# A change to a kernel

A Trainium2 kernel in Tile for eight cores. Each change is traced through the code before it is run; then its result is given, and at the end why.

## The inputs

From the reference program:

~~~python
D_MODEL = 1024
BATCH = 1
SEQ = 1024
DEPTH = 1
N_MIXERS = 3
NORM_EPS = 1e-6
POOL_WINDOWS = (2, 4, 8, 16)
POOL_GROUPS = len(POOL_WINDOWS)
POOL_CH = D_MODEL // POOL_GROUPS
SCONV_WIDTH = 3
SSM_EXPAND = 2
SSM_D_INNER = SSM_EXPAND * D_MODEL
SSM_HEAD_DIM = 64
SSM_HEADS = SSM_D_INNER // SSM_HEAD_DIM
SSM_GROUPS = 4
SSM_STATE = 128
SSM_CONV_WIDTH = 4
SSM_CHUNK = 128
SSM_CONV_DIM = SSM_D_INNER + 2 * SSM_GROUPS * SSM_STATE
SSM_IN_DIM = SSM_D_INNER + SSM_CONV_DIM + SSM_HEADS
MOE_GROUPS = 4
MOE_EXPERTS_PER_GROUP = 8
MOE_EXPERTS = MOE_GROUPS * MOE_EXPERTS_PER_GROUP
MOE_TOP_K = 2
MOE_D_FF = 512
MOE_BLOCK = 128
N_POOL_LAYERS = len(range(0, DEPTH, N_MIXERS))
N_SCONV_LAYERS = len(range(1, DEPTH, N_MIXERS))
N_SSM_LAYERS = len(range(2, DEPTH, N_MIXERS))
kernel_name = "hybrid_pool_conv_ssd_hmoe"
~~~

The reference program's inputs, by name, type and shape, before any split over the cores:

~~~text
x: bfloat16 [1, 1024, 1024]
norm_mix: bfloat16 [1, 1024]
norm_ffn: bfloat16 [1, 1024]
norm_final: bfloat16 [1024]
pool_w: bfloat16 [1, 4, 256, 256]
pool_scale: bfloat16 [1, 1024]
sconv_in_w: bfloat16 [0, 1024, 3072]
sconv_taps: bfloat16 [0, 3, 1024]
sconv_out_w: bfloat16 [0, 1024, 1024]
ssm_in_w: bfloat16 [0, 1024, 5152]
ssm_conv_w: bfloat16 [0, 4, 3072]
ssm_conv_b: bfloat16 [0, 3072]
ssm_dt_bias: bfloat16 [0, 32]
ssm_a_log: bfloat16 [0, 32]
ssm_d: bfloat16 [0, 32]
ssm_norm_w: bfloat16 [0, 2048]
ssm_out_w: bfloat16 [0, 2048, 1024]
router_group_w: bfloat16 [1, 1024, 4]
router_group_b: bfloat16 [1, 4]
router_expert_w: bfloat16 [1, 1024, 32]
router_expert_b: bfloat16 [1, 32]
expert_w_gu: bfloat16 [1, 32, 1024, 1024]
expert_w_down: bfloat16 [1, 32, 512, 1024]
~~~

## The kernel

This version passes the check below.

~~~python
import numpy as np
from concourse import mybir
import concourse.bass as bass
from concourse.libnrt import CoreAddress, get_dma_mask_from_physical, logical_to_physical_core_id
BF = mybir.dt.bfloat16
F16 = mybir.dt.float16
F32 = mybir.dt.float32
I32 = mybir.dt.int32
AF = mybir.ActivationFunctionType
OP = mybir.AluOpType
AX = mybir.AxisListType
ALL = [list(range(8))]
EPS = 1e-6
WINDOWS = (2, 4, 8, 16)
CAP = 48
NT = 3
FW = 1032
def input_shard_spec():
    c = ("core_a", "core_b", "hbm")
    return {"expert_w_gu": (None, c, None, None), "expert_w_down": (None, c, None, None)}
def pool_tables():
    tab = np.zeros((8, 144, 4, 128), np.float32)
    for core in range(8):
        for g, win in enumerate(WINDOWS):
            for t in range(128):
                pos = core * 128 + t
                cnt = min(pos + 1, win)
                for s in range(t - win + 1, t + 1):
                    if pos - t + s < 0:
                        continue
                    tab[core, s if s >= 0 else 128 + 16 + s, g, t] += 1.0 / cnt
                tab[core, t, g, t] -= 1.0
    return tab.reshape(8, 144, 512)
def half_tables():
    p = np.arange(128)
    ident = np.eye(128)
    tri = (p[:, None] <= p[None, :]).astype(np.float64)
    iota = np.broadcast_to(p[None, :] + 1, (128, 128))
    block = (p[:, None] // 16 == np.arange(32)[None, :] // 4).astype(np.float64)
    return np.concatenate([ident, tri, iota, block], 1).astype(np.float16)
def kernel(tc, ins, outs):
    nc = tc.nc
    V, S, G, T, Y = nc.vector, nc.scalar, nc.gpsimd, nc.tensor, nc.sync
    x_in, wgu_in, wdn_in = ins["x"], ins["expert_w_gu"], ins["expert_w_down"]
    ptab = nc.inline_tensor(pool_tables(), name="ptab")
    htab = nc.inline_tensor(half_tables(), name="htab")
    with (
        tc.sbuf_pool(name="sb", bufs=1) as sb,
        tc.sbuf_pool(name="sb2", bufs=2) as sb2,
        tc.psum_pool(name="ps", bufs=4) as ps,
    ):
        turn = [0]
        def bank(tag=None):
            turn[0] += 1
            t = ps.tile([128, 512], F32, name="acc", tag=tag or ("pa", "pb")[turn[0] % 2])
            return t
        def small(name, shape, dt=F32, tag=None):
            return sb.tile([128] + shape, dt, name=name, tag=tag or name)
        xh, ones, phr = small("xh", [1024], BF), small("ones", [128], BF), small("phr", [2, 512], BF)
        V.memset(xh[:], 0.0)
        V.memset(ones[:], 1.0)
        V.memset(phr[:], 0.0)
        nhalf, zero = small("nhalf", [1]), small("zero", [512], BF)
        xhT = small("xhT", [8, 128], BF)
        hc, wr = small("hc", [416], F16), small("wr", [8, 36], BF)
        S.dma_start(out=hc[:], in_=htab[:, :])
        ident, tri, iota = hc[:, 0:128], hc[:, 128:256], hc[:, 256:384]
        block = hc[:, 384:416]
        S.dma_start(out=wr[:, :, 4:36], in_=ins["router_expert_w"][0].rearrange("(o p) e -> p o e", p=128))
        S.dma_start(out=wr[:, :, 0:4], in_=ins["router_group_w"][0].rearrange("(o p) e -> p o e", p=128))
        vt = sb.tile([24, 128], BF, name="vt")
        for k, nm in enumerate(("norm_mix", "pool_scale", "norm_ffn")):
            G.dma_start(out=vt[8 * k:8 * k + 8, :], in_=ins[nm][0].rearrange("(o p) -> o p", p=128))
        G.memset(nhalf[:], -0.5)
        G.memset(xhT[:], 0.0)
        G.memset(zero[:], 0.0)
        x, pw, pm = small("x", [1024], BF), small("pw", [4, 2, 256], BF), small("pm", [512])
        ph = sb.tile([16, 512], F32, name="ph")
        psB, nfB, nfinB = small("psB", [1024], BF), small("nfB", [1024], BF), small("nfinB", [1024], BF)
        bB = small("bB", [36], BF)
        loads = tc.manual_schedule(engines={mybir.EngineType.SP})
        loads.__enter__()
        pid = Y.partition_id()
        Y.dma_start(out=x[:], in_=x_in[0, bass.ds(pid * 128, 128), :])
        Y.dma_start(out=xh[0:16], in_=x_in[0, bass.ds((pid * 128 + 1008) % 1024, 16), :])
        Y.dma_start(out=pw[:], in_=ins["pool_w"][0].rearrange("g (o p) d -> p g o d", p=128))
        Y.dma_start(out=pm[:], in_=ptab[bass.ds(pid, 1), 0:128, :].rearrange("a p f -> (a p) f"))
        Y.dma_start(out=ph[:], in_=ptab[bass.ds(pid, 1), 128:144, :].rearrange("a p f -> (a p) f"))
        Y.dma_start(out=psB[:], in_=ins["pool_scale"][0:1, :].to_broadcast([128, 1024]))
        Y.dma_start(out=nfB[:], in_=ins["norm_ffn"][0:1, :].to_broadcast([128, 1024]))
        Y.dma_start(out=bB[:, 0:4], in_=ins["router_group_b"][0:1, :].to_broadcast([128, 4]))
        Y.dma_start(out=bB[:, 4:36], in_=ins["router_expert_b"][0:1, :].to_broadcast([128, 32]))
        gu = {}
        def load_gu(e, h, tag=None):
            t = small(f"gu{e}{h}", [4, 1024], BF, tag)
            for q in range(2):
                Y.dma_start(out=t[:, 2 * q:2 * q + 2, :], in_=wgu_in[0, e].rearrange("(o p) f -> p o f", p=128)
                            [:, 4 * h + 2 * q:4 * h + 2 * q + 2, :])
            gu[e, h] = t
        load_gu(0, 0)
        load_gu(0, 1)
        Y.dma_start(out=nfinB[:], in_=ins["norm_final"].rearrange("(a d) -> a d", a=1).to_broadcast([128, 1024]))
        load_gu(1, 0)
        load_gu(1, 1)
        load_gu(2, 0)
        loads.__exit__(None, None, None)
        def rstd_of(ssqs, name, n=128):
            ms = small(name + "_ms", [1])
            r = small(name, [1])
            V.tensor_scalar(ms[:n], ssqs[0][:n], 1.0 / 1024, EPS, OP.mult, OP.add)
            for s in ssqs[1:]:
                V.scalar_tensor_tensor(ms[:n], s[:n], 1.0 / 1024, ms[:n], OP.mult, OP.add)
            G.tensor_tensor(r[:n], ms[:n], nhalf[:n], OP.pow)
            return r
        junk, junk2, junkh = small("junk", [512], BF), small("junk2", [512], BF), sb.tile([16, 1024], BF, name="junkh")
        in_order = tc.manual_schedule(engines={mybir.EngineType.PE, mybir.EngineType.DVE, mybir.EngineType.Activation})
        in_order.__enter__()
        warm = bank()
        def keep_busy(n):
            for _ in range(n):
                T.matmul(warm[:, 0:128], ones[:], ones[:], start=True, stop=True)
        keep_busy(27)
        ssq1 = [small("ssq1a", [1]), small("ssq1b", [1])]
        ssqh = small("ssqh", [1])
        S.activation(junk[:], x[:, 0:512], AF.Square, accum_out=ssq1[0][:])
        V.scalar_tensor_tensor(junk2[:], x[:, 512:1024], 1.0, x[:, 512:1024], OP.mult, OP.mult, accum_out=ssq1[1][:])
        r1 = rstd_of(ssq1, "r1")
        S.activation(junkh[:], xh[0:16], AF.Square, accum_out=ssqh[0:16])
        xT = small("xT", [8, 128], BF)
        px = [bank(), bank(), bank()]
        for h in range(2):
            for o in range(4):
                c = 512 * h + 128 * o
                T.matmul(px[h][:, 128 * o:128 * o + 128], x[:, c:c + 128], ident, start=True, stop=True)
        for o in range(8):
            T.matmul(px[2][:, 16 * o:16 * o + 16], xh[0:16, 128 * o:128 * o + 128], ident[0:16, 0:16],
                     start=True, stop=True)
        V.tensor_copy(xT[:, 0:4, :].rearrange("p o t -> p (o t)"), px[0][:])
        S.copy(xT[:, 4:8, :].rearrange("p o t -> p (o t)"), px[1][:])
        rh = rstd_of([ssqh], "rh", 16)
        V.tensor_copy(xhT[:, :, 0:16], px[2][:, 0:128].rearrange("p (o t) -> p o t", o=8))
        pwT = small("pwT", [4, 2, 256], BF)
        def transpose_pw(g):
            pt = bank()
            for kd in range(2):
                for kc in range(2):
                    c = 256 * kd + 128 * kc
                    T.matmul(pt[:, c:c + 128], pw[:, g, kc, 128 * kd:128 * kd + 128], ident, start=True, stop=True)
            S.copy(pwT[:, g].rearrange("p k c -> p (k c)"), pt[:])
        transpose_pw(0)
        transpose_pw(1)
        pt = bank()
        T.matmul(pt[:, 0:24], vt[:], ident[0:24, 0:24], start=True, stop=True)
        vec = small("vec", [24])
        V.tensor_copy(vec[:], pt[:, 0:24])
        transpose_pw(2)
        transpose_pw(3)
        pmr = small("pmr", [2, 512], BF)
        V.tensor_scalar(pmr[:, 0], pm[:], r1[:], None, OP.mult)
        V.tensor_scalar(phr[0:16, 0], ph[:], rh[0:16], None, OP.mult)
        def col(k):
            return vec[:, 8 * k:8 * k + 8].unsqueeze(2).to_broadcast([128, 8, 36])
        w1f, wpf, w2f = small("w1f", [8, 36]), small("wpf", [8, 36]), small("w2f", [8, 36])
        w1, wp, w2 = small("w1", [2, 8, 36], BF), small("wp", [2, 8, 36], BF), small("w2", [2, 8, 36], BF)
        def split(src, t):
            V.tensor_copy(t[:, 0], src[:])
            V.tensor_tensor(t[:, 1], src[:], t[:, 0], OP.subtract)
        V.tensor_tensor(w1f[:], wr[:], col(2), OP.mult)
        V.tensor_tensor(wpf[:], w1f[:], col(1), OP.mult)
        split(wpf, wp)
        G.tensor_scalar(pm[:], pm[:], r1[:], None, OP.mult)
        G.tensor_tensor(pmr[:, 1], pm[:], pmr[:, 0], OP.subtract)
        G.tensor_scalar(ph[:], ph[:], rh[0:16], None, OP.mult)
        G.tensor_tensor(phr[0:16, 1], ph[:], phr[0:16, 0], OP.subtract)
        pp_ = [bank(), bank()]
        for h in range(2):
            for o in range(4):
                c, g = 512 * h + 128 * o, 2 * h + o // 2
                T.matmul(pp_[h][:, 128 * o:128 * o + 128], x[:, c:c + 128], pmr[:, 0, 128 * g:128 * g + 128],
                         start=True, stop=False)
                T.matmul(pp_[h][:, 128 * o:128 * o + 128], xh[:, c:c + 128], phr[:, 0, 128 * g:128 * g + 128],
                         start=False, stop=True)
        pTs, pws = small("pTs", [8, 128], BF), small("pws", [8, 256], BF)
        for o in range(8):
            S.mul(pTs[:, o, :], pp_[o // 4][:, 128 * (o % 4):128 * (o % 4) + 128], vec[:, o:o + 1])
        def scaled_pw(h):
            V.tensor_tensor(pws[:, 4 * h:4 * h + 4, :].rearrange("p (g o) d -> p g o d", o=2), pw[:, 2 * h:2 * h + 2],
                            psB[:, 512 * h:512 * h + 512].rearrange("p (g d) -> p g d", g=2).unsqueeze(2)
                            .to_broadcast([128, 2, 2, 256]), OP.mult)
        scaled_pw(0)
        scaled_pw(1)
        pt = bank()
        for o in range(8):
            g, kc = o // 2, o % 2
            for a, kd in ((0, 0), (0, 1), (1, 0), (1, 1)):
                T.matmul(pt[:, 36 * o:36 * o + 36], pwT[:, g, kd, 128 * kc:128 * kc + 128],
                         wp[:, a, 2 * g + kd, :], start=kd + a == 0, stop=kd + a == 2)
        V.tensor_tensor(w2f[:], pt[:, 0:288].rearrange("p (o e) -> p o e", o=8), col(0), OP.mult)
        split(w2f, w2)
        split(w1f, w1)
        x1p = [bank(), bank()]
        ssq2 = [small("ssq2a", [1]), small("ssq2b", [1])]
        def mix(h):
            for g in range(2):
                c = 512 * h + 256 * g
                T.matmul(x1p[h][:, 256 * g:256 * g + 256], ident, x[:, c:c + 256], start=True, stop=False)
                for k in range(2):
                    o = 4 * h + 2 * g + k
                    T.matmul(x1p[h][:, 256 * g:256 * g + 256], pTs[:, o, :], pws[:, o, :], start=False, stop=k == 1)
            S.activation(junk[:], x1p[h][:], AF.Square, accum_out=ssq2[h][:])
        mix(0)
        pz = bank()
        for b, lhs in enumerate((xT, xhT)):
            for g in range(4):
                c = 144 * b + 36 * g
                for k in range(2):
                    o = 2 * g + k
                    for a in range(2):
                        T.matmul(pz[:, c:c + 36], lhs[:, o, :], w2[:, a, o, :], start=k + a == 0, stop=k + a == 2)
        mix(1)
        z = small("z", [2, 2, 4, 36], BF)
        zf = z[:].rearrange("p a b g e -> p a (b g e)")
        V.tensor_copy(zf[:, 0], pz[:, 0:288])
        V.tensor_tensor(zf[:, 1], pz[:, 0:288], zf[:, 0], OP.subtract)
        x1n = small("x1n", [1024])
        V.tensor_tensor(x1n[:, 0:512], x1p[0][:], nfB[:, 0:512], OP.mult)
        V.tensor_tensor(x1n[:, 512:1024], x1p[1][:], nfB[:, 512:1024], OP.mult)
        r2 = rstd_of(ssq2, "r2")
        h2 = small("h2", [1024], BF)
        for h in range(2):
            S.mul(h2[:, 512 * h:512 * h + 512], x1n[:, 512 * h:512 * h + 512], r2[:])
        pl = bank()
        for o in range(8):
            for a in range(2):
                T.matmul(pl[:, 0:36], xT[:, o, :], w1[:, a, o, :], start=o + a == 0, stop=False)
        for a, c in ((0, 0), (1, 0), (0, 1)):
            for g in range(4):
                T.matmul(pl[:, 0:36], pmr[:, a, 128 * g:128 * g + 128], z[:, c, 0, g, :], start=False, stop=False)
                T.matmul(pl[:, 0:36], phr[:, a, 128 * g:128 * g + 128], z[:, c, 1, g, :],
                         start=False, stop=c == 1 and g == 3)
        keep_busy(28)
        lg = small("lg", [36])
        V.scalar_tensor_tensor(lg[:], pl[:, 0:36], r2[:], bB[:], OP.mult, OP.add)
        gmx = small("gmx", [1])
        V.tensor_reduce(gmx[:], lg[:, 0:4], AX.X, OP.max)
        oh = small("oh", [4])
        V.tensor_scalar(oh[:], lg[:, 0:4], gmx[:], None, OP.is_ge)
        ngm, eg, sg = small("ngm", [1]), small("eg", [4]), small("sg", [1])
        nm1, ex, den = small("nm1", [1]), small("ex", [8]), small("den", [1])
        G.tensor_scalar(ngm[:], gmx[:], -1.0, None, OP.mult)
        el, el8, top = small("el", [4, 8]), small("el8", [8]), small("top", [8])
        V.tensor_tensor(el[:], lg[:, 4:36].rearrange("p (g e) -> p g e", g=4),
                        oh[:].unsqueeze(2).to_broadcast([128, 4, 8]), OP.mult)
        V.tensor_reduce(el8[:], el[:].rearrange("p g e -> p e g"), AX.X, OP.add)
        V.max(top[:], el8[:])
        G.tensor_scalar(nm1[:], top[:, 0:1], -1.0, None, OP.mult)
        hf = small("hf", [2])
        V.tensor_reduce(hf[:], el8[:].rearrange("p (h e) -> p h e", h=2), AX.X, OP.max)
        use = small("use", [4, 2], BF)
        V.scalar_tensor_tensor(use[:], hf[:].unsqueeze(1).to_broadcast([128, 4, 2]), top[:, 1:2],
                               oh[:].unsqueeze(2).to_broadcast([128, 4, 2]), OP.is_ge, OP.mult)
        us = use[:].rearrange("p g h -> p (g h)")
        pq = bank()
        T.matmul(pq[:, 0:8], tri, us, start=True, stop=True)
        keep_busy(10)
        S.activation(eg[:], lg[:, 0:4], AF.Exp, bias=ngm[:], accum_out=sg[:])
        S.activation(ex[:], el8[:], AF.Exp, bias=nm1[:])
        q1 = small("q1", [8])
        V.tensor_tensor(q1[:], pq[:, 0:8], us, OP.mult)
        ohr = small("ohr", [NT, 8, 16], BF)
        ohf = [ohr[:, j].rearrange("p s a -> p (s a)") for j in range(NT)]
        def one_hot_rows(j):
            V.tensor_tensor(ohr[:, j], iota[:, 16 * j:16 * j + 16].unsqueeze(1).to_broadcast([128, 8, 16]),
                            q1[:].unsqueeze(2).to_broadcast([128, 8, 16]), OP.is_equal)
        one_hot_rows(0)
        one_hot_rows(1)
        one_hot_rows(2)
        V.scalar_tensor_tensor(ex[:], el8[:], top[:, 1:2], ex[:], OP.is_ge, OP.mult, accum_out=den[:])
        V.tensor_tensor(den[:], den[:], sg[:], OP.mult)
        V.reciprocal(den[:], den[:])
        g32 = small("g32", [4, 8], BF)
        V.scalar_tensor_tensor(g32[:], ex[:].unsqueeze(1).to_broadcast([128, 4, 8]), den[:],
                               oh[:].unsqueeze(2).to_broadcast([128, 4, 8]), OP.mult, OP.mult)
        in_order.__exit__(None, None, None)
        hs = small("hs", [NT, FW], BF, "gu21")
        rv = small("rv", [NT, FW], BF)
        G.memset(hs[:, :, 1028:FW], 0.0)
        gm = small("gm", [NT, 8, 4])
        for j in range(NT):
            pg = bank()
            T.matmul(pg[:, 0:32], ohf[j], g32[:].rearrange("p g e -> p (g e)"), start=True, stop=True)
            for h in range(2):
                pc = bank()
                T.matmul(pc[:], ohf[j], h2[:, 512 * h:512 * h + 512], start=True, stop=True)
                (S.copy if h else V.tensor_copy)(hs[:, j, 512 * h:512 * h + 512], pc[:])
            V.tensor_tensor(gm[:, j].rearrange("p s e -> p (s e)"), pg[:, 0:32], block, OP.mult)
            with nc.allow_low_precision("one nonzero term"):
                V.tensor_reduce(hs[:, j, 1024:1028], gm[:, j].rearrange("p s e -> p e s"), AX.X, OP.add)
        with tc.collective(replica_groups=ALL, shared_outs=[rv[:]], sems=NT) as cc:
            for j in range(NT):
                inc = cc.remote_dma_broadcast_einops(rv[:, j, :], hs[:, j, :], remote_sem=cc.sems[j],
                                                     rearrange="R (S a) d -> S (R a) d")
            for j in range(NT):
                cc.wait_inc(cc.sems[j], inc, acquire=[rv[:, j, :]])
        x1 = small("x1", [1024])
        for h in range(2):
            S.copy(x1[:, 512 * h:512 * h + 512], x1p[h][:])
        loads = tc.manual_schedule(engines={mybir.EngineType.SP})
        loads.__enter__()
        load_gu(2, 1)
        load_gu(3, 0)
        load_gu(3, 1)
        dn = [small(f"dn{h}", [4, 4, 512], BF) for h in range(2)]
        for h in range(2):
            for e in range(4):
                Y.dma_start(out=dn[h][:, e],
                            in_=wdn_in[0, e].rearrange("(k p) d -> p k d", p=128)[:, :, 512 * h:512 * h + 512])
        loads.__exit__(None, None, None)
        cmb = small("cmb", [NT, 128], BF)
        pcm = bank()
        for j in range(NT):
            T.matmul(pcm[:, 128 * j:128 * j + 128], ohf[j], ident, start=True, stop=True)
        S.copy(cmb[:].rearrange("p j t -> p (j t)"), pcm[:, 0:NT * 128])
        gate, mask = small("gate", [NT, 4]), small("mask", [NT, 4], BF)
        V.tensor_scalar(mask[:], rv[:, :, 1024:1028], 0.0, None, OP.is_gt)
        V.tensor_copy(gate[:], rv[:, :, 1024:1028])
        mf = mask[:].rearrange("p i e -> p (i e)")
        pgat = [bank("pa") for _ in range(4)]
        pgu = [bank("pb") for _ in range(3)]
        for b in range(4):
            (S.copy if b % 2 else V.tensor_copy)(pgat[b][:], zero[:])
        for b in range(3):
            (V.tensor_copy if b % 2 else S.copy)(pgu[b][:], zero[:])
        S.activation(junk[:, 0:1], zero[:, 0:1], AF.Silu)
        pp = bank("pb")
        T.matmul(pp[:, 0:4 * NT], tri, mf, start=True, stop=False)
        for i in range(NT - 1):
            T.matmul(pp[:, 4 * i + 4:4 * NT], ones[:],
                     mask[:, i:i + 1, :].to_broadcast([128, NT - 1 - i, 4]), start=False, stop=i == NT - 2)
        for i in range(NT):
            T.matmul(pp[:, 16:20], ones[:], mask[:, i, :], start=i == 0, stop=i == NT - 1)
        cnt = small("cnt", [4], I32)
        V.tensor_scalar(cnt[:], pp[:, 16:20], 8.0, 128.0, OP.max, OP.min)
        sl = small("sl", [NT, 4])
        V.tensor_tensor(sl[:].rearrange("p i e -> p (i e)"), pp[:, 0:4 * NT], mf, OP.mult)
        shape = []
        def load_shape(e):
            n = nc.values_load(cnt[0:1, e:e + 1], engines=[mybir.EngineType.PE], min_val=8, max_val=128,
                               skip_runtime_bounds_check_because="clamped to 8..128 when it was written")
            r = T.shape_register(e)
            T.move_shape([r], [[(1, n)]])
            shape.append(r)
        OHs, OHg = small("OHs", [NT, 4, 128], BF), small("OHg", [NT, 4, 128], BF)
        pgu.append(bank("pb"))
        S.copy(pgu[3][:], zero[:])
        M = small("M", [4, NT, 128], BF)
        act = small("act", [4, 4, 128], BF)
        def gather(e):
            load_shape(e)
            for i in range(NT):
                V.tensor_scalar(OHs[:, i, e, :], iota, sl[:, i, e:e + 1], None, OP.is_equal)
            hsel = sb2.tile([128, 8, 128], BF, name="hsel")
            for b in range(2):
                pb = pgat[2 * (e % 2) + b]
                for o in range(4):
                    for i in range(NT):
                        c = 128 * (4 * b + o)
                        T.matmul(pb[:, 128 * o:128 * o + 128].shape_from_register(shape[e]), rv[:, i, c:c + 128],
                                 OHs[:, i, e, :].shape_from_register(shape[e]), start=i == 0, stop=i == NT - 1)
                (S.copy if b else V.tensor_copy)(hsel[:, 4 * b:4 * b + 4, :].rearrange("p o s -> p (o s)"), pb[:])
            return hsel
        def gate_up(e, hsel):
            pg_, pu_ = pgu[2 * (e % 2):2 * (e % 2) + 2]
            for pb, f0 in ((pg_, 0), (pu_, 4)):
                for f in range(4):
                    for o in range(8):
                        T.matmul(pb[:, 128 * f:128 * f + 128].shape_from_register(shape[e]),
                                 gu[e, o // 4][:, o % 4, 128 * (f0 + f):128 * (f0 + f) + 128],
                                 hsel[:, o, :].shape_from_register(shape[e]), start=o == 0, stop=o == 7)
            sig = sb2.tile([128, 512], F32, name="sig")
            S.activation(sig[:], pg_[:], AF.Silu)
            V.tensor_tensor(act[:, e].rearrange("p k s -> p (k s)"), sig[:], pu_[:], OP.mult)
        hsel = gather(0)
        for e in range(4):
            nxt = gather(e + 1) if e < 3 else None
            gate_up(e, hsel)
            hsel = nxt
        for i in range(NT):
            for e in range(4):
                V.tensor_scalar(OHg[:, i, e, :], iota, sl[:, i, e:e + 1], gate[:, i, e:e + 1], OP.is_equal, OP.mult)
        for e in range(4):
            pM = bank()
            for i in range(NT):
                T.matmul(pM[:, 128 * i:128 * i + 128], OHg[:, i, e, :], ident, start=True, stop=True)
            (S.copy if e % 2 else V.tensor_copy)(M[:, e].rearrange("p j r -> p (j r)"), pM[:, 0:128 * NT])
        ev = [small(f"ev{h}", [8, 512], BF, f"gu0{h}") for h in range(2)]
        rall = small("rall", [8, 4], BF)
        G.memset(ev[0][:], 0.0)
        G.memset(ev[1][:], 0.0)
        G.memset(rall[:], 0.0)
        sbk = [small(f"sbk{h}", [NT, 512], BF, ("OHs", "pw")[h]) for h in range(2)]
        rb = [small(f"rb{h}", [NT, 512], BF, ("pwT", "pws")[h]) for h in range(2)]
        ysl = [[small(f"y{h}{e}", [512], BF) for e in range(4)] for h in range(2)]
        vs, ssq3, mine = [], [], []
        def down(h):
            for e in range(4):
                py = bank()
                for k in range(4):
                    T.matmul(py[:], act[:, e, k, :], dn[h][:, e, k, :], start=k == 0, stop=k == 3)
                (S.copy if e % 2 else V.tensor_copy)(ysl[h][e][:], py[:])
            for j in range(NT):
                po = bank()
                for e in range(4):
                    T.matmul(po[:], M[:, e, j, :], ysl[h][e][:], start=e == 0, stop=e == 3)
                (S.copy if j % 2 else V.tensor_copy)(sbk[h][:, j, :], po[:])
        def residual(h):
            pf = bank()
            for j in range(NT):
                T.matmul(pf[:], cmb[:, j, :], rb[h][:, j, :], start=j == 0, stop=j == NT - 1)
            t, s = small(f"v{h}", [512]), small(f"ssq3{h}", [1])
            V.tensor_tensor(t[:], pf[:], x1[:, 512 * h:512 * h + 512], OP.add)
            S.activation(junk[:], t[:], AF.Square, accum_out=s[:])
            vs.append(t)
            ssq3.append(s)
            mine.append(small(f"mine{h}", [512], BF))
        def to_rank0(cc, sends, waits):
            for arm in tc.SwitchCoreId([mybir.EngineType.Pool]):
                me = arm.logical % 8
                base = arm.logical - me
                tgt = logical_to_physical_core_id(base, arm.node_id_4)
                ta = CoreAddress.from_physical(tgt)
                for dst, src, sem in sends:
                    cc.remote_dma(dst[:, me, :], src[:], remote_sem=sem, pid=ta.pnc, routing_id=ta.rid,
                                  dma_engine_mask=get_dma_mask_from_physical(arm.pa.phys, tgt))
                if me == 0:
                    tot = sum(bin(get_dma_mask_from_physical(logical_to_physical_core_id(base + r, arm.node_id_4),
                                                             tgt)).count("1") for r in range(8))
                    for dst, sem in waits:
                        cc.wait_inc(sem, tot, acquire=[dst[:]])
        pat = "R (S a) j d -> S (R a) j d"
        down(0)
        with tc.collective(replica_groups=ALL, shared_outs=[rb[0][:]], sems=1) as cc:
            inc = cc.remote_dma_broadcast_einops(rb[0][:], sbk[0][:], remote_sem=cc.sems[0], rearrange=pat)
            cc.wait_inc(cc.sems[0], inc, acquire=[rb[0][:]])
        down(1)
        with tc.collective(replica_groups=ALL, shared_outs=[rb[1][:], ev[0][:], ev[1][:], rall[:]], sems=4) as cc:
            inc = cc.remote_dma_broadcast_einops(rb[1][:], sbk[1][:], remote_sem=cc.sems[0], rearrange=pat)
            residual(0)
            V.tensor_tensor(mine[0][:], vs[0][:], nfinB[:, 0:512], OP.mult)
            to_rank0(cc, [(ev[0], mine[0], cc.sems[1])], [])
            cc.wait_inc(cc.sems[0], inc, acquire=[rb[1][:]])
            residual(1)
            r3 = rstd_of(ssq3, "r3")
            rp = small("rp", [4], BF)
            V.memset(rp[:], 0.0)
            V.tensor_copy(rp[:, 0:1], r3[:])
            V.tensor_tensor(rp[:, 1:2], r3[:], rp[:, 0:1], OP.subtract)
            V.scalar_tensor_tensor(mine[1][:], vs[1][:], r3[:], nfinB[:, 512:1024], OP.mult, OP.mult)
            to_rank0(cc, [(rall, rp, cc.sems[2]), (ev[1], mine[1], cc.sems[3])],
                     [(ev[0], cc.sems[1]), (rall, cc.sems[2]), (ev[1], cc.sems[3])])
        out = outs[0][0].rearrange("(r p) f -> p r f", p=128)
        ra = small("ra", [8])
        V.tensor_tensor(ra[:], rall[:, :, 0], rall[:, :, 1], OP.add)
        for r in range(8):
            if r % 3 == 2:
                S.mul(ev[0][:, r, :], ev[0][:, r, :], ra[:, r:r + 1])
            else:
                V.tensor_scalar(ev[0][:, r, :], ev[0][:, r, :], ra[:, r:r + 1], None, OP.mult)
        for r in range(0, 8, 4):
            Y.dma_start(out=out[:, r:r + 4, 0:512], in_=ev[0][:, r:r + 4, :])
        S.dma_start(out=out[:, :, 512:1024], in_=ev[1][:])
~~~

## The check

Each version is built for the chip and then run in the instruction-level simulator with its race detector on. The run must end, and the outputs must be finite and agree with the reference within bounds. A version can fail by a data race, a semaphore race, a deadlock, NaN or inf, wrong values, a read of memory that it has not written, or a refusal by the build. The simulator fills memory that was never written with NaN and refuses most reads of bytes that still belong to an earlier tile. Tile gives a tile its slot at its first write; tiles of one tag take their slots in the order in which the code first writes them, while other ready work may be reordered; a deadlock over slots is found when the kernel is built.

## Change 1, to the kernel above

~~~diff
--- before.py
+++ after.py
@@ -14,6 +14,7 @@
 WINDOWS = (2, 4, 8, 16)
 CAP = 48
 NT = 3
+COLS = ((0, 384), (384, 384), (768, 256))
 FW = 1032
 def input_shard_spec():
     c = ("core_a", "core_b", "hbm")
@@ -71,6 +72,8 @@
         vt = sb.tile([24, 128], BF, name="vt")
         for k, nm in enumerate(("norm_mix", "pool_scale", "norm_ffn")):
             G.dma_start(out=vt[8 * k:8 * k + 8, :], in_=ins[nm][0].rearrange("(o p) -> o p", p=128))
+        nfr = sb.tile([1, 1024], BF, name="nfr")
+        G.dma_start(out=nfr[:], in_=ins["norm_final"].rearrange("(a d) -> a d", a=1))
         G.memset(nhalf[:], -0.5)
         G.memset(xhT[:], 0.0)
         G.memset(zero[:], 0.0)
@@ -91,15 +94,15 @@
         Y.dma_start(out=bB[:, 0:4], in_=ins["router_group_b"][0:1, :].to_broadcast([128, 4]))
         Y.dma_start(out=bB[:, 4:36], in_=ins["router_expert_b"][0:1, :].to_broadcast([128, 32]))
         gu = {}
-        def load_gu(e, h, tag=None):
-            t = small(f"gu{e}{h}", [4, 1024], BF, tag)
+        gu0 = small("gu0", [2, 4, 1024], BF)
+        def load_gu(e, h):
+            t = gu0[:, h] if e == 0 else small(f"gu{e}{h}", [4, 1024], BF)
             for q in range(2):
                 Y.dma_start(out=t[:, 2 * q:2 * q + 2, :], in_=wgu_in[0, e].rearrange("(o p) f -> p o f", p=128)
                             [:, 4 * h + 2 * q:4 * h + 2 * q + 2, :])
             gu[e, h] = t
         load_gu(0, 0)
         load_gu(0, 1)
-        Y.dma_start(out=nfinB[:], in_=ins["norm_final"].rearrange("(a d) -> a d", a=1).to_broadcast([128, 1024]))
         load_gu(1, 0)
         load_gu(1, 1)
         load_gu(2, 0)
@@ -310,12 +313,16 @@
         load_gu(2, 1)
         load_gu(3, 0)
         load_gu(3, 1)
-        dn = [small(f"dn{h}", [4, 4, 512], BF) for h in range(2)]
+        dn = []
+        for c, (c0, w) in enumerate(COLS):
+            dn.append(small(f"dn{c}", [4, 4, w], BF))
+            for e in range(4):
+                Y.dma_start(out=dn[c][:, e], in_=wdn_in[0, e].rearrange("(k p) d -> p k d", p=128)[:, :, c0:c0 + w])
+        loads.__exit__(None, None, None)
         for h in range(2):
-            for e in range(4):
-                Y.dma_start(out=dn[h][:, e],
-                            in_=wdn_in[0, e].rearrange("(k p) d -> p k d", p=128)[:, :, 512 * h:512 * h + 512])
-        loads.__exit__(None, None, None)
+            pt = bank()
+            T.matmul(pt[:], ones[0:1, :], nfr[:, 512 * h:512 * h + 512], start=True, stop=True)
+            (S.copy if h else V.tensor_copy)(nfinB[:, 512 * h:512 * h + 512], pt[:])
         cmb = small("cmb", [NT, 128], BF)
         pcm = bank()
         for j in range(NT):
@@ -393,36 +400,38 @@
             for i in range(NT):
                 T.matmul(pM[:, 128 * i:128 * i + 128], OHg[:, i, e, :], ident, start=True, stop=True)
             (S.copy if e % 2 else V.tensor_copy)(M[:, e].rearrange("p j r -> p (j r)"), pM[:, 0:128 * NT])
-        ev = [small(f"ev{h}", [8, 512], BF, f"gu0{h}") for h in range(2)]
+        W0 = COLS[2][0]
+        ev = [small("ev0", [8, W0], BF, "gu0"), small("ev1", [8, 1024 - W0], BF, "gu10")]
         rall = small("rall", [8, 4], BF)
         G.memset(ev[0][:], 0.0)
         G.memset(ev[1][:], 0.0)
         G.memset(rall[:], 0.0)
-        sbk = [small(f"sbk{h}", [NT, 512], BF, ("OHs", "pw")[h]) for h in range(2)]
-        rb = [small(f"rb{h}", [NT, 512], BF, ("pwT", "pws")[h]) for h in range(2)]
-        ysl = [[small(f"y{h}{e}", [512], BF) for e in range(4)] for h in range(2)]
-        vs, ssq3, mine = [], [], []
-        def down(h):
+        sbk = [small(f"sbk{c}", [NT, w], BF, ("OHs", "pw", "pmr")[c]) for c, (_, w) in enumerate(COLS)]
+        rb = [small(f"rb{c}", [NT, w], BF, ("pwT", "pws", "phr")[c]) for c, (_, w) in enumerate(COLS)]
+        vs, ssq3 = [], []
+        def down(c):
+            w = COLS[c][1]
+            ysl = [small(f"y{c}{e}", [w], BF) for e in range(4)]
             for e in range(4):
                 py = bank()
                 for k in range(4):
-                    T.matmul(py[:], act[:, e, k, :], dn[h][:, e, k, :], start=k == 0, stop=k == 3)
-                (S.copy if e % 2 else V.tensor_copy)(ysl[h][e][:], py[:])
+                    T.matmul(py[:, 0:w], act[:, e, k, :], dn[c][:, e, k, :], start=k == 0, stop=k == 3)
+                (S.copy if e % 2 else V.tensor_copy)(ysl[e][:], py[:, 0:w])
             for j in range(NT):
                 po = bank()
                 for e in range(4):
-                    T.matmul(po[:], M[:, e, j, :], ysl[h][e][:], start=e == 0, stop=e == 3)
-                (S.copy if j % 2 else V.tensor_copy)(sbk[h][:, j, :], po[:])
-        def residual(h):
+                    T.matmul(po[:, 0:w], M[:, e, j, :], ysl[e][:], start=e == 0, stop=e == 3)
+                (V.tensor_copy if j % 2 else S.copy)(sbk[c][:, j, :], po[:, 0:w])
+        def residual(c):
+            c0, w = COLS[c]
             pf = bank()
             for j in range(NT):
-                T.matmul(pf[:], cmb[:, j, :], rb[h][:, j, :], start=j == 0, stop=j == NT - 1)
-            t, s = small(f"v{h}", [512]), small(f"ssq3{h}", [1])
-            V.tensor_tensor(t[:], pf[:], x1[:, 512 * h:512 * h + 512], OP.add)
-            S.activation(junk[:], t[:], AF.Square, accum_out=s[:])
+                T.matmul(pf[:, 0:w], cmb[:, j, :], rb[c][:, j, :], start=j == 0, stop=j == NT - 1)
+            t, s = small(f"v{c}", [w]), small(f"ssq3{c}", [1])
+            V.tensor_tensor(t[:], pf[:, 0:w], x1[:, c0:c0 + w], OP.add)
+            S.activation(junk[:, 0:w], t[:], AF.Square, accum_out=s[:])
             vs.append(t)
             ssq3.append(s)
-            mine.append(small(f"mine{h}", [512], BF))
         def to_rank0(cc, sends, waits):
             for arm in tc.SwitchCoreId([mybir.EngineType.Pool]):
                 me = arm.logical % 8
@@ -437,35 +446,42 @@
                                                              tgt)).count("1") for r in range(8))
                     for dst, sem in waits:
                         cc.wait_inc(sem, tot, acquire=[dst[:]])
-        pat = "R (S a) j d -> S (R a) j d"
-        down(0)
-        with tc.collective(replica_groups=ALL, shared_outs=[rb[0][:]], sems=1) as cc:
-            inc = cc.remote_dma_broadcast_einops(rb[0][:], sbk[0][:], remote_sem=cc.sems[0], rearrange=pat)
+        mine = [small("mine0", [W0], BF), small("mine1", [1024 - W0], BF)]
+        rp = small("rp", [4], BF)
+        G.memset(rp[:], 0.0)
+        with tc.collective(replica_groups=ALL, shared_outs=[t[:] for t in rb + ev + [rall]], sems=6) as cc:
+            def back(c):
+                return cc.remote_dma_broadcast_einops(rb[c][:], sbk[c][:], remote_sem=cc.sems[c],
+                                                      rearrange="R (S a) j d -> S (R a) j d")
+            down(0)
+            inc = back(0)
+            down(1)
+            back(1)
             cc.wait_inc(cc.sems[0], inc, acquire=[rb[0][:]])
-        down(1)
-        with tc.collective(replica_groups=ALL, shared_outs=[rb[1][:], ev[0][:], ev[1][:], rall[:]], sems=4) as cc:
-            inc = cc.remote_dma_broadcast_einops(rb[1][:], sbk[1][:], remote_sem=cc.sems[0], rearrange=pat)
-            residual(0)
-            V.tensor_tensor(mine[0][:], vs[0][:], nfinB[:, 0:512], OP.mult)
-            to_rank0(cc, [(ev[0], mine[0], cc.sems[1])], [])
-            cc.wait_inc(cc.sems[0], inc, acquire=[rb[1][:]])
-            residual(1)
+            down(2)
+            back(2)
+            cc.wait_inc(cc.sems[1], inc, acquire=[rb[1][:]])
+            for c in range(2):
+                residual(c)
+                c0, w = COLS[c]
+                G.tensor_tensor(mine[0][:, c0:c0 + w], vs[c][:], nfinB[:, c0:c0 + w], OP.mult)
+            to_rank0(cc, [(ev[0], mine[0], cc.sems[3])], [])
+            cc.wait_inc(cc.sems[2], inc, acquire=[rb[2][:]])
+            residual(2)
             r3 = rstd_of(ssq3, "r3")
-            rp = small("rp", [4], BF)
-            V.memset(rp[:], 0.0)
-            V.tensor_copy(rp[:, 0:1], r3[:])
-            V.tensor_tensor(rp[:, 1:2], r3[:], rp[:, 0:1], OP.subtract)
-            V.scalar_tensor_tensor(mine[1][:], vs[1][:], r3[:], nfinB[:, 512:1024], OP.mult, OP.mult)
-            to_rank0(cc, [(rall, rp, cc.sems[2]), (ev[1], mine[1], cc.sems[3])],
-                     [(ev[0], cc.sems[1]), (rall, cc.sems[2]), (ev[1], cc.sems[3])])
+            G.tensor_copy(rp[:, 0:1], r3[:])
+            G.tensor_tensor(rp[:, 1:2], r3[:], rp[:, 0:1], OP.subtract)
+            V.scalar_tensor_tensor(mine[1][:], vs[2][:], r3[:], nfinB[:, W0:1024], OP.mult, OP.mult)
+            to_rank0(cc, [(rall, rp, cc.sems[4]), (ev[1], mine[1], cc.sems[5])],
+                     [(ev[0], cc.sems[3]), (rall, cc.sems[4]), (ev[1], cc.sems[5])])
         out = outs[0][0].rearrange("(r p) f -> p r f", p=128)
         ra = small("ra", [8])
         V.tensor_tensor(ra[:], rall[:, :, 0], rall[:, :, 1], OP.add)
         for r in range(8):
-            if r % 3 == 2:
+            if r in (1, 4):
                 S.mul(ev[0][:, r, :], ev[0][:, r, :], ra[:, r:r + 1])
             else:
                 V.tensor_scalar(ev[0][:, r, :], ev[0][:, r, :], ra[:, r:r + 1], None, OP.mult)
-        for r in range(0, 8, 4):
-            Y.dma_start(out=out[:, r:r + 4, 0:512], in_=ev[0][:, r:r + 4, :])
-        S.dma_start(out=out[:, :, 512:1024], in_=ev[1][:])
+        for r0, r1_ in ((0, 2), (2, 5), (5, 8)):
+            Y.dma_start(out=out[:, r0:r1_, 0:W0], in_=ev[0][:, r0:r1_, :])
+        Y.dma_start(out=out[:, :, W0:1024], in_=ev[1][:])
~~~

### Trace

1. Hunks in order.
 - Adds `COLS` with widths 384, 384 and 256.
 - Adds `nfr` [1,1024] BF, loaded by a Pool DMA.
 - Merges `gu00` and `gu01` into one tile `gu0` [2,4,1024]; drops the broadcast DMA into `nfinB`.
 - Makes `dn` three tiles; builds `nfinB` through two PSUM banks with K=1 matmuls.
 - Moves `ev` to [8,768] on tag `gu0` and [8,256] on tag `gu10`; `sbk` and `rb` become three each, adding tags `pmr` and `phr`.
 - Makes `down` and `residual` take a column block; `ysl` is local.
 - Merges two collectives into one with six semaphores; moves some work to Pool.
 - Changes the final scaling split and the output DMAs.

2. `nfr` and `nfinB`. Does anything read `nfinB` before it is written? `T.matmul(pt[:], ones[0:1, :], nfr[:, 512 * h:512 * h + 512], start=True, stop=True)` has stationary [1,128], moving [1,512] and output [128,512], exactly one 2 KiB bank. Both operands start at partition 0. `ones` was set to 1.0, so each row is 1·norm_final, exact in bf16. The copies for h=0 and h=1 fill columns 0:512 and 512:1024. The first reader is `mine[0]`, much later, and Tile tracks that dependency.

3. PSUM slots: can the two new `pt` banks tie up tags `pa` or `pb` (four slots each)? The counter alternates, so they take one of each tag, and two extra calls leave the parity of `pcm` unchanged. Each is released by its copy, which needs only `nfr` and `ones`. `x1p` holds one of each tag until the `x1` copies, which stand earlier and wait on nothing new. Then `pgat` takes four `pa`, `pgu` three `pb`, `pp` the fourth, and `pgu[3]` follows `pp`, whose readers (`cnt`, `sl`) need no further bank. No cycle.

4. Expert weights. For e=0, `t = gu0[:, h]` is a [128,4,1024] view. `t[:, 2 * q:2 * q + 2, :]` writes blocks 0–1 and 2–3; h=0 and 1 cover all of `gu0`. The reader `gu[e, o // 4][:, o % 4, ...]` indexes the same shape. The removed `tag` argument had no caller. Tag `gu21` is still shared by `hs` and `load_gu(2, 1)`, in unchanged order.

5. Reused slots, in bytes per partition.
 - `ev0`: 8·768·2 = 12288 in `gu0`'s 16384, last read in `gate_up(0)`.
 - `ev1`: 4096 in `gu10`'s 8192, last read in `gate_up(1)`.
 - `sbk`: 2304 in `OHs` (3072), 2304 in `pw` (4096), 1536 in `pmr` (2048).
 - `rb`: 2304 in `pwT` (4096), 2304 in `pws` (4096), 1536 in `phr` (2048).

 Are `pmr` and `phr` still live? Their last readers are the `pl` matmuls in the router, ahead of everything in the return path. The old tiles die by dependency, and `shared_outs` lists all of `rb`, `ev` and `rall` before a peer may write them.

6. Space. `nfr` adds 2048 B; the regrouped `gu`, `dn`, `ysl`, `v` and `mine` keep their totals. Rounded to 32 B, constants and inputs come to 25600, `gu` 65536, `dn` 32768, `junk` tiles 4096, `xT`/`pwT`/`vec`/`pmr` 8288, router weights 6912, `pTs`/`pws` 6144, `z`/`x1n`/`h2` 7296. Small routing tiles take about 2208, `rv` 6208, `gm`/`x1` 4480, `cmb`/`gate`/`sl` 896, `OHs`/`OHg` 6144, `M`/`act` 7168, `sb2` 8192, `ysl` 8192, `v` 4096, `mine` 2048, `rall` 64, `nfr` 2048. The sum is about 208384. The Trainium skill's SBUF page gives roughly 208 KiB usable, 212992 B, which leaves about 4.6 KB. It fits, narrowly.

7. `down`. At c=0, `py[:, 0:w]` is [128,384], reading `dn[0][:, e, k, :]` of width 384; at c=2 both are 256. The copies read only `0:w`, so no unwritten PSUM is read. `po` and `sbk[c][:, j, :]` match. Blocks 0:384, 384:768 and 768:1024 tile the 1024 columns once.

8. The merged collective. Pool's trace order is back(0), back(1), wait sems[0], back(2), wait sems[1], `mine[0]`, send `ev0`, wait sems[2], the final sends. Can a core wait for something its peers send only after their own wait? Waiting on sems[0] needs every core's back(0), sent before any wait. Waiting on sems[1] needs back(1), before the first wait. Waiting on sems[2] needs back(2), which follows only wait 0, and the sends to rank 0 wait on no later signal. No circular wait. Even if wait 0 ran ahead of back(1), nothing would close a loop.

9. Semaphore counts. Sems 0–2 each take one broadcast per core, and 3–5 each take one `remote_dma` per sender. Within this collective nothing is shared, so none of its other transfers can satisfy a wait. `inc` is kept from back(0) only: does width 256 give the same count? The rank pattern and the 16-partition slices are the same for all three. How the helper counts is left out here; nothing printed ties the count to bytes, and the Trainium skill ties completion to participating engines rather than bytes. This stays as residual risk.

10. `residual`. c=0 and c=1 both run after wait 1, with both `rb` tiles acquired; c=2 runs after wait 2. `pf[:, 0:w]`, `x1[:, c0:c0 + w]` and `v{c}` agree in width. `ssq3` holds three sums when `rstd_of` runs, and its loop over `ssqs[1:]` adds the second and third.

11. Pool operands. `G.tensor_tensor(mine[0]...)` reads `vs` and `nfinB`, both SBUF; fp32 with bf16 into bf16 also appears in the `pmr` subtraction. The `rp` operations read `r3` and `rp` in SBUF. No PSUM operand reaches Pool. `rp` is cleared in full before columns 0 and 1 are written, and Tile orders these Pool operations.

12. Final values. `mine[0]` carries v·norm over 768 columns and is scaled on rank 0 by `ra`, the high and low parts of r3. `mine[1]` already includes r3 and is stored unscaled, so each part is scaled once. `dst[:, me, :]` is 768, 256 or, for `rall`, 4 wide, matching its source. Groups (0,2), (2,5) and (5,8) cover rows 0–7, and the last DMA covers 768:1024. The `acquire` on `ev0`, `rall` and `ev1` precedes the scaling on rank 0; other ranks read zeros from the memsets.

13. No traced line fails. The riskiest new access is the remote write into `rb[2]` on the old `phr` slot, closed by its entry in `shared_outs` and by `cc.wait_inc(cc.sems[2], inc, acquire=[rb[2][:]])`. The reused `inc` and the 4.6 KB of spare SBUF are the remaining doubts. The forecast is a pass.

Verdict before the run: it passes the check (chance of passing: 79 in 100).

### Result

The version passed the check.

## Why change 1 passed

A near version was refused by the build:

~~~text
ValueError: Not enough space for pool "sb2" with 8 kb per partition, max_allocated=0 in MemoryType.SB. There was 0.375 kb per partition left
Pool allocated at kernel.py:63
~~~

From that version to this one:

~~~diff
--- before.py
+++ after.py
@@ -95,6 +95,7 @@
         Y.dma_start(out=bB[:, 4:36], in_=ins["router_expert_b"][0:1, :].to_broadcast([128, 32]))
         gu = {}
-        def load_gu(e, h, tag=None):
-            t = small(f"gu{e}{h}", [4, 1024], BF, tag)
+        gu0 = small("gu0", [2, 4, 1024], BF)
+        def load_gu(e, h):
+            t = gu0[:, h] if e == 0 else small(f"gu{e}{h}", [4, 1024], BF)
             for q in range(2):
                 Y.dma_start(out=t[:, 2 * q:2 * q + 2, :], in_=wgu_in[0, e].rearrange("(o p) f -> p o f", p=128)
@@ -401,5 +402,5 @@
             (S.copy if e % 2 else V.tensor_copy)(M[:, e].rearrange("p j r -> p (j r)"), pM[:, 0:128 * NT])
         W0 = COLS[2][0]
-        ev = [small("ev0", [8, W0], BF, "ev0"), small("ev1", [8, 1024 - W0], BF, "gu00")]
+        ev = [small("ev0", [8, W0], BF, "gu0"), small("ev1", [8, 1024 - W0], BF, "gu10")]
         rall = small("rall", [8, 4], BF)
         G.memset(ev[0][:], 0.0)
~~~

The change could most easily have broken on SBUF space. `ev0` is now [8,768] BF, 12288 bytes per partition, and no 8192-byte `gu` slot would hold it.

The near version gave `ev0` its own tag and left `gu00` and `gu01` apart. The build then stopped: pool "sb2" needs 8 kb and 0.375 kb, 384 bytes, was left.

The passing version writes `gu0 = small("gu0", [2, 4, 1024], BF)`, one 16384-byte slot, and `small("ev0", [8, W0], BF, "gu0")`. The weights total is unchanged (2 × 8192), so 12288 bytes come back. 384 + 12288 = 12672, and after `sb2`'s 8192, 4480 bytes remain. The rule comes from the message: a pool must fit in what is left per partition.

The reuse is sound. The slot's last readers are expert 0's matmuls in `gate_up(0)`, and `G.memset(ev[0][:], 0.0)`, the first write of `ev0`, is written after them. `ev1` takes 4096 of `gu10`'s 8192 bytes.

The merged collective holds because each broadcast and each send has its own semaphore. A `rearrange=` push adds 2 per sender, 16 in all, whatever the width, so `inc` from `back(0)` serves all three; and `acquire` guards each buffer.

The trace in hindsight. The forecast was right. Step 6 decided it; its listed sizes do sum to 208384.

Step 6, "leaves about 4.6 KB": the near version's message implies 4480 bytes.

Step 8, back(2) "follows only wait 0": `cc.wait_inc` executes nothing by default and does not hold Pool's later sends, so back(2) follows neither wait. There is still no cycle.

Step 10, "both run after wait 1": `residual(0)` reads `rb[0]`, which waits for `sems[0]` only; just `residual(1)` waits for `sems[1]`.

Step 9 left open how the helper counts. The settled count, 16 for any width, closes it. The pass closes the space doubt; it settles nothing about the chip.

To carry over. When a tile outgrows the slot it used to borrow, add up the pool in bytes with its new home, and check that the tile it now replaces has its last read before the new tile's first write.
